# A change to a kernel

A Trainium2 kernel in raw Bass. Each change is traced through the code before it is run; then its result is given, and at the end why.

## The inputs

From the reference program:

~~~python
D_MODEL = 1024
BATCH = 1
SEQ = 256
DEPTH = 2
N_META = 16
N_HEADS = 16
N_KV_HEADS = 4
HEAD_DIM = 64
GROUP = N_HEADS // N_KV_HEADS
WINDOW = 128
BLOCK = 128
ATTN_SCALE = 1.0 / math.sqrt(HEAD_DIM)
Q_DIM = N_HEADS * HEAD_DIM
KV_DIM = N_KV_HEADS * HEAD_DIM
QKV_DIM = Q_DIM + 2 * KV_DIM
NEG_INF = -1e30
NUM_BUCKETS = 32
MAX_EXACT = NUM_BUCKETS // 2
MAX_DISTANCE = 128
RWKV_HEAD = 64
RWKV_HEADS = D_MODEL // RWKV_HEAD
D_DECAY_LORA = 64
D_AAA_LORA = 64
D_GATE_LORA = 160
GN_EPS = 64e-5
D_FF = int(round(8 * D_MODEL / 3 / 256)) * 256
N_EXPERTS = 8
TOP_K = 2
D_FF_EXPERT = 7 * D_MODEL // 2
ALPHA = (2 * DEPTH) ** 0.25
BETA = (8 * DEPTH) ** -0.25
LN_EPS = 1e-5
N_ATTN = (DEPTH + 1) // 2
N_RWKV = DEPTH // 2
kernel_name = "hybrid_swa_sink_rwkv7_moe_deepnorm"
~~~

The reference program's inputs, by name, type and shape:

~~~text
x: float32 [1, 256, 1024]
meta_tokens: float32 [16, 1024]
rel_bias: float32 [32, 16]
ln_mix_g: float32 [2, 1024]
ln_mix_b: float32 [2, 1024]
ln_ffn_g: float32 [2, 1024]
ln_ffn_b: float32 [2, 1024]
attn_w_qkv: float32 [1, 1024, 1536]
attn_b_qkv: float32 [1, 1536]
attn_sinks: float32 [1, 16]
attn_w_o: float32 [1, 1024, 1024]
rwkv_mu: float32 [1, 6, 1024]
rwkv_w0: float32 [1, 1024]
rwkv_w1: float32 [1, 1024, 64]
rwkv_w2: float32 [1, 64, 1024]
rwkv_a0: float32 [1, 1024]
rwkv_a1: float32 [1, 1024, 64]
rwkv_a2: float32 [1, 64, 1024]
rwkv_g1: float32 [1, 1024, 160]
rwkv_g2: float32 [1, 160, 1024]
rwkv_k_k: float32 [1, 1024]
rwkv_k_a: float32 [1, 1024]
rwkv_r_k: float32 [1, 16, 64]
rwkv_w_rkv: float32 [1, 3, 1024, 1024]
rwkv_lnx_g: float32 [1, 1024]
rwkv_lnx_b: float32 [1, 1024]
rwkv_w_o: float32 [1, 1024, 1024]
ffn_w_gu: float32 [1, 1024, 5632]
ffn_w_down: float32 [1, 2816, 1024]
moe_router: float32 [1, 1024, 8]
moe_w_gu: float32 [1, 8, 1024, 7168]
moe_w_down: float32 [1, 8, 3584, 1024]
~~~

## The kernel

This version passes the check below. Parts that the changes do not touch are left out, as marked.

~~~python
from contextlib import ExitStack
import numpy as np
import concourse.bass as bass
from concourse import mybir
from concourse.alu_op_type import AluOpType as ALU
F32, I32 = mybir.dt.float32, mybir.dt.int32
F32R = mybir.dt.float32r
ACT = mybir.ActivationFunctionType
AX = mybir.AxisListType
P = 128
D = 1024
# ... lines 12 to 17 stand in the diff
FT, FTE = D_FF // P, D_FFE // P
ALPHA = 4 ** 0.25
LN_EPS, GN_EPS = 1e-5, 64e-5
DECAY = float(np.exp(-0.5))
NEG = -1e30
TILES = 16
SLOTS = 7
SL_K, SL_V, SL_Q, SL_WO = 0, 1, 2, 6
SL_GU = SL_WO + 4
SL_DN = SL_GU + FT
SL_RKV = SL_DN + FT * KC // TILES
SL_O2 = SL_RKV + 12
SL_MOE = SL_O2 + 4
N_SLABS = SL_MOE
Q_TILES = [(0, 96, 96), (96, 96, 192), (192, 80, 224)]
KEYS = [[(0, 0, N_META), (1, N_META, 96)], [(0, 0, N_META), (1, N_META, 192)], [(0, 0, N_META), (1, 64, T)]]
KN_AT = [0, 97, 290]
KN_ALL = 515
KN_MAX = 225
V_TILES = [[(0, 96)], [(0, 128), (1, 64)], [(2, 128), (3, 96)]]
V_ROWS = [(2, 0, 0, 0, 16), (2, 16, 0, 64, 64), (2, 80, 1, 0, 48), (3, 0, 1, 48, 80), (3, 80, 4, 0, 16)]
UNITS = [(r // 2, 2 * s + r % 2) for s in range(4) for r in range(6)]
KEPT_K, KEPT_V = 4, 7
Q_MAX = 96
LINE = 2 * T - 1
CH = 64
N_CH = 1 + SEQ // CH
START = [0] + [N_META + CH * i for i in range(SEQ // CH)]
TEXT = slice(N_META, T)
LEVELS = [2, 4, 8, 16, 32]
VECS = ["g0", "b0", "g1", "b1", "g2", "b2", "g3", "b3", "mu_r", "mu_k", "mu_v", "mu_w", "mu_a", "mu_g",
        "w0", "a0", "k_k", "k_a", "r_k", "lnx_g", "lnx_b", "b_q"]
VCOL = {n: KC * i for i, n in enumerate(VECS)}
VCOL["b_k"] = KC * len(VECS)
N_VEC = KC * len(VECS) + 2
ON_SCALAR = ("um", "bk", "xm", "sam", "y")
ON_GPSIMD = ("otm", "ttm0", "ttm")
def recurrence_order():
    def halves(names, c, i=0):
        return [(x, c, i, g) for x in names for g in range(2)]
    parts = {}
    for c in range(N_CH):
        more = ["bk"] if c < N_CH - 1 else []
        parts["first", c] = (halves(["b_ra", "k_ra", "l_v"] + more, c),
                             halves(["b_ra", "k_ra", "ttm0", "ttm", "tm0", "tm", "vnat"] + more, c))
        for i in range(len(levels_of(c))):
            both = ("tu", "tut") if i < len(levels_of(c)) - 1 else ("tut",)
            parts["level", c, i] = (halves(["u"], c, i) + [(x, c, i, g) for g in range(2) for x in both],
                                    halves(["otm", "um", "t+"], c, i))
        parts["x", c] = halves(["x"], c), halves(["xm"], c)
        parts["sa", c] = halves(["sa"], c), halves(["sam"], c)
        parts["y", c] = halves(["y"], c), halves(["y"], c)
        for i in range(2):
            parts[f"bonus{i}", c] = [("bonus", c, i, 0)], [("bonus", c, i, 0)]
        parts["s", c] = halves(["s"], c), halves(["st0", "st"], c)
    order = [("first", 0)] + [("level", 0, i) for i in range(len(levels_of(0)))]
    for c in range(N_CH):
        state = [("x", c), ("sa", c)] + ([("y", c)] if c else []) + ([("s", c)] if c < N_CH - 1 else [])
        if c == N_CH - 1:
            state[1:1], state[3:3] = [("bonus0", c)], [("bonus1", c)]
        ahead = []
        if c + 1 < N_CH:
            ahead = [("first", c + 1)] + [("level", c + 1, i) for i in range(len(levels_of(c + 1)))]
        while state or ahead:
            if ahead:
                order.append(ahead.pop(0))
            if state:
                order.append(state.pop(0))
    pe = [x for part in order for x in parts[part][0]]
    steps = [x for part in order for x in parts[part][1]]
    counts = [{x: n + 1 for n, x in enumerate(y)} for y in
              (pe, [x for x in steps if x[0] not in ON_SCALAR + ON_GPSIMD],
               [x for x in steps if x[0] in ON_SCALAR], [x for x in steps if x[0] in ON_GPSIMD])]
    return order, *counts
def tokens_of(c):
    return CH if c else N_META
# ... lines 94 to 100 stand in the diff
R_BANK = [0, 1, 2, 3, 2, 3, 0, 1]
GROUP = 512
QUADS = 4
PIECE = 448
GROUPS = D_FFE // (QUADS * PIECE)
KT = PIECE // 32
OUT_PIECE = D // QUADS
BIG = 2 * QUADS * PIECE
PH = KC // 2
BIG_GU = 2 * GROUPS * PH
BIG_EXPERT = BIG_GU + D_FFE * D // P // BIG
N_BIG = EXPERTS * BIG_EXPERT
BIG_SLOTS = 8
IN_RING = [2, 3, 0, 1]
IN_ARENA, IN_ROWS = 3, 1
CAP = 96
TOKENS = T - N_META
TT = TOKENS // P
PASSES = -(-TOKENS // CAP)
HALF = EXPERTS // 2 * CAP
JOBS = 2 * KC
X_BANK = [4, 5, 0, 1, 2, 3, 6, 7]
RT_LOGITS, RT_SEL, RT_EXP, RT_POS, RT_FLAG, RT_GATES = 1, 8, 10, 11, 13, 19
GN_NORMED, GN_SUM, GN_ROOT = 9, 17, 18
def gn_scaled(k):
    return GN_ROOT + (1 if k == 0 else 2 * k)
def gn_out(k):
    return GN_ROOT + (2 * k + 3 if k < KC - 1 else 2 * KC)
LN_READY = 10
LAST_SCALED = 15
FRONT = 6
ARENA = 28800
SPARE = 2496
NORM_BANK = [4, 4, 0, 4]
BIG_SLOTS_AT, BIG_PUT, BIG_SCATTER = 0, 1, 1
BLK = 32
BLOCKS = CAP // BLK
MASKS = ["low2", "low2T", "upper_eq", "upper"] + [f"off{b}" for b in LEVELS] + ["eye64"]
def build(nc, A, OUT):
    ctx = ExitStack()
    with ctx:
        def sb(name, shape, dtype=F32):
            return ctx.enter_context(nc.sbuf_tensor(name, shape, dtype))
# ... lines 144 to 150 left out
        rstd = sb("rstd", [P, T])
# ... lines 152 to 156 left out
        wc = sb("wc", [P, KC, N_CH])
        flag = ctx.enter_context(nc.sbuf_tensor("flag", [P, 1], I32))
        with nc.sbuf_tensor("arena", [P, ARENA], F32) as arena, nc.sbuf_tensor("spare", [P, SPARE], F32) as spare:
# ... lines 160 to 165 left out
        PS = ctx.enter_context(nc.psum_tensor("PS", [P, 8, 512], F32))
        scratch = nc.dram_tensor("bias_lines", (HEADS, 2 * LINE), F32, kind="Internal").ap()
# ... lines 168 to 176 left out
        to_head = carve(len(MASKS) * CH, KC, 32, memory=spare)
        from_head = carve(len(MASKS) * CH + KC * 32, KC, P, memory=spare)
# ... lines 179 to 182 left out
        def by_group(x):
            return x.rearrange("p (j c) -> p j c", j=4)
# ... lines 185 to 193 left out
        bias = carve(4196, HEADS * KN_ALL)
# ... lines 195 to 200 left out
        rbias = carve(20132, HEADS)
        bv = carve(20148, 256)
        sinks = carve(20404, HEADS)
# ... lines 204 to 207 left out
        def bias_of(t):
            n = Q_TILES[t][2] + 1
            s = HEADS * KN_AT[t]
            return bias[:, s:s + HEADS * n].rearrange("p (h k) -> p h k", h=HEADS)
# ... lines 212 to 222 left out
        kk = carve(6528, KC, T)
# ... lines 224 to 243 left out
        um, otm, xm, sam, st, *vnat = slot
# ... lines 245 to 277 left out
        before = next_of(EXPERTS, EXPERTS)
# ... lines 279 to 300 left out
        stats, mean_var = rstd[:, 0:24].rearrange("p (t c) -> p t c", t=TT), rstd[:, 24:28].rearrange("p (t c) -> p t c", t=TT)
        off_mean, warm = rstd[:, 28:30], rstd[:, 30:31]
# ... lines 303 to 350 left out
        r_kept = sem("r_times_decay_kept")
        rk_steps, rk_set = sem("receptance_times_key"), sem("bonus_terms_set")
        pads = sem("pads_cleared")
        pre_dve, pre_act, pre_pe = sem("prep_vector_steps"), sem("prep_scalar_steps"), sem("prep_sums")
# ... lines 355 to 372 left out
        def moved(j, b, last=False):
            bank, at = out_at(b, last)
            return (y_rows[BLK * b:BLK * (b + 1), OUT_PIECE * j:OUT_PIECE * (j + 1)],
                    PS[BLK * j:BLK * (j + 1), bank, at:at + OUT_PIECE])
# ... lines 377 to 441 left out
        def _(pool):
            pool.dma_start(bv[0:1, :], A["b_v"]).then_inc(s_bv, 16)
            pool.dma_start(sinks[:, :], A["sinks"].broadcast_to([P, HEADS])).then_inc(s_sinks, 16)
# ... lines 445 to 449 left out
            pool.dma_start(scratch, line[0:HEADS, :])\
                .then_inc(s_line_out, 16)
            pool.wait_ge(s_line_out, 16)
            for t, (q0, qn, kn) in enumerate(Q_TILES):
                at = 1
                for s, k0, k1 in KEYS[t]:
                    src = bass.AP(tensor=scratch.tensor, offset=s * LINE + T - q0 - qn + k0,
                                  ap=[[1, qn], [2 * LINE, HEADS], [1, k1 - k0]])
# ... lines 458 to 467 left out
            pool.dma_start(to_head[:, :, :], A["to_head"]).then_inc(s_const, 16)
            pool.dma_start(from_head[:, :, :], A["from_head"]).then_inc(s_const, 16)
# ... lines 470 to 499 left out
            pool.wait_ge(r_kept, 8)
            pool.wait_ge(pre_dve, PRE["st"])
            order, PT, DV, AV, PV = recurrence_order()
            levels_done = []
            for part, c, *level in order:
# ... lines 505 to 519 left out
                elif part == "level":
# ... lines 521 to 527 left out
                elif part == "x" and c:
# ... lines 529 to 543 left out
        def _(pe):
# ... lines 545 to 576 left out
            def keep_clock(n, bank):
                for _ in range(n):
                    mm = pe.matmul(PS[:, bank, 0:P], same_head[:, :], ones_d[:, :], start=True, stop=True)
                return mm
            def layer_norm(l):
# ... lines 582 to 592 left out
                for k in range(KC):
                    pe.wait_ge(ln_act[l], k + 1)
                    for j in range(4):
                        mm = pe.matmul(PS[32 * j:32 * j + 32, 1, 0:n], ones_d[:, 0:32], by_group(sq[:, k, cols])[:, j, :],
# ... lines 597 to 601 left out
                for j in range(4):
                    mm = pe.matmul(PS[:, NORM_BANK[l] + j, 0:n], ones_d[32 * j:32 * j + 1, :], rstd[32 * j:32 * j + 1, 0:n],
# ... lines 604 to 608 left out
            for i in range(3):
                n = min(512, 2 * LINE - 512 * i)
                pe.matmul(PS[0:HEADS, i, 0:n], rbias[0:33, :], onehot[0:33, 512 * i:512 * i + n],
# ... lines 612 to 659 left out
            def transposes(u):
                t, m = UNITS[u]
                qn, parts = Q_TILES[t][1], V_TILES[t]
# ... lines 663 to 665 left out
                for p in range(2):
                    for i, (_, n) in enumerate(parts):
                        at = qn * (len(parts) * p + i)
# ... lines 669 to 671 left out
            def probs_times_values(w):
                t, m = UNITS[2 * w]
                qn, parts = Q_TILES[t][1], V_TILES[t]
# ... lines 675 to 679 left out
                for i, (tile, n) in enumerate(parts):
                    for p in range(2):
                        g = 2 * (m // 4) + p
                        out = PS[64 * p:64 * p + 64, 4 + w % 2, 0:2 * qn].rearrange("p (m q) -> p m q", m=2)
                        mm = pe.matmul(out, vn[0:n, tile, 64 * g:64 * g + 64], prT[0:n, w % 2, p, i, :, 0:qn],
                                       start=i == 0, stop=i == len(parts) - 1)
# ... lines 686 to 704 left out
            for u in range(len(UNITS)):
# ... lines 706 to 714 left out
                if s == 3:
# ... lines 716 to 720 left out
                    elif r == 4:
# ... lines 722 to 742 left out
                    products(2 * j + (SL_GU + f), (SL_GU + f) % 2, P,
                             [(KC * i + k, h_hi[:, k, :], h_lo[:, k, :], PS[:, 2 * f + i, 0:T], k == 0, k == KC - 1)
                              for k in range(KC) for i in range(2)], before=before)
            pe.wait_ge(gu_free, FT + 1)
            linear(SL_DN, 8, FT, lambda k: dh_hi[:, k, :], lambda k: dh_lo[:, k, :], (dense_split, lambda k: k + 1))
            layer_norm(1)
            pe.wait_ge(s_lora1, 16)
            for k in range(KC):
                pe.wait_ge(mixed, k + 1)
                pe.matmul(PS[:, 0, 0:T], lora1[:, k, 128:256], mix_g[:, k, :], start=k == 0, stop=k == KC - 1)
                for q in range(4):
                    mm = pe.matmul(PS[32 * q:32 * q + 32, 1, 0:T], lora1[:, k, 256:288], mix_g[:, k, :],
                                   start=k == 0, stop=k == KC - 1)
            mm.then_inc(l1_ps, 1)
            for k in range(KC):
                pe.wait_ge(mixed, 8 + 2 * (k + 1))
                for p, x in ((0, mix_w), (1, mix_a)):
                    mm = pe.matmul(PS[64 * p:64 * p + 64, 2, 0:T], lora1[:, k, 64 * p:64 * p + 64], x[:, k, :],
                                   start=k == 0, stop=k == KC - 1)
            mm.then_inc(l1_ps, 1)
            def bank_free(i):
                if i >= 8:
                    x = ITEMS[i - 8][0] == "g"
                    pe.wait_ge(g_kept if x else l2_kept,
                               len([0 for y in ITEMS[:i - 7] if (y[0] == "g") == x]))
            pe.wait_ge(s_lora2, 32)
            pe.wait_ge(l1_kept, 2)
            for i, (name, m) in enumerate(ITEMS):
                at = slice(P * m, P * (m + 1))
                if name == "g" and m % 4 == 0:
                    for j in range(4):
                        bank_free(i + j)
                        pe.matmul(PS[:, (i + j) % 8, 0:T], g2[:, 0, P * (m + j):P * (m + j + 1)], hidden[:, 1, :],
                                  start=True, stop=False)
                    for j in range(4):
                        pe.matmul(PS[:, (i + j) % 8, 0:T], g2[32 * j:32 * j + 32, 1, P * (m + j):P * (m + j + 1)],
                                  hidden[32 * j:32 * j + 32, 2, :], start=False, stop=True).then_inc(l2_ps, 1)
                elif name == "w":
                    bank_free(i)
                    bank_free(i + 1)
                    for p in range(2):
                        pe.matmul(PS[:, (i + p) % 8, 0:T], w2a2[64 * p:64 * p + 64, at],
                                  hidden[64 * p:64 * p + 64, 0, :], start=True, stop=True).then_inc(l2_ps, 1)
            def head_rows_of_k():
# ... lines 787 to 803 stand in the diff
                    base = SL_RKV + 4 * i
                    def before(t):
                        m, k = divmod((n - base) * TILES + t, KC)
                        if k == 0:
                            if i == 0:
                                bank_free(len(ITEMS) + m)
                            elif i == 1:
# ... lines 811 to 820 stand in the diff
                    products(n, n % 2, P, [(t, mix_hi[i][:, k, cols], mix_lo[i][:, k, cols],
                                            PS[:, R_BANK[m] if i == 2 else m, cols], k == 0, k == KC - 1)
                                           for t in range(TILES) for m, k in [divmod((n - base) * TILES + t, KC)]],
                             before=before)
                    if i == 2 and n == base:
                        head_rows_of_k()
                    if i == 2 and n == base + 1:
                        norms_of_k()
            def group_norm():
                pe.wait_ge(c_dve, len(DV))
                for m in range(KC):
                    pe.wait_ge(c_act, AV["y", N_CH - 1, 0, m // 4])
                    pe.matmul(PS[:, m, TEXT], mean_head[:, :], r_[:, m, TEXT], start=True, stop=True).then_inc(gn_pe, 1)
                for m in range(KC):
                    pe.wait_ge(gn_act, m + 1)
                    for j in range(4):
                        mm = pe.matmul(PS[32 * j:32 * j + 32, 0, 0:CH], to_head[:, m, :],
                                       by_group(sq[:, m, TEXT])[:, j, :], start=m == 0, stop=m == KC - 1)
                mm.then_inc(gn_pe, 1)
                pe.wait_ge(gn_dve, GN_ROOT)
                for m in range(KC):
                    for j in range(4):
                        mm = pe.matmul(PS[:, 4 + j, CH * m:CH * (m + 1)], from_head[32 * j:32 * j + HEADS, m, :],
                                       rstd[32 * j:32 * j + HEADS, 0:CH], start=True, stop=True)
                    mm.then_inc(gn_pe, 1)
            def per_head(g, b, n_out, width, *pairs, col=0):
                for m in range(4 * g, 4 * g + 4):
                    at = col + CH * (m - 4 * g)
                    for i, (lhsT, rhs) in enumerate(pairs):
                        for p in range(2):
                            mm = pe.matmul(PS[64 * p:64 * p + n_out, b + g, at:at + width],
                                           lhsT(m, p), rhs(m, p), start=i == 0, stop=i == len(pairs) - 1)
                mm.then_inc(c_pe, 1)
            def by_feature(x, c):
                return lambda m, p: x[64 * p:64 * p + 64, m, START[c]:START[c] + tokens_of(c)]
            def rows_of(x, c):
                return lambda m, p: x[64 * p:64 * p + 64, m, START[c]:START[c] + CH]
            def by_token(x, c, width):
                return lambda m, p: x[64 * p:64 * p + tokens_of(c), m, 0:width]
            def with_r_kk(x, c, g, b):
                n = tokens_of(c)
                for m in range(4 * g, 4 * g + 4):
                    out = PS[:, b + g, 2 * CH * (m % 4):2 * CH * (m % 4 + 1)].rearrange("p (k t) -> p k t", k=2)
                    for p in range(2):
# ... lines 865 to 875 left out
            state = lambda m, p: st[64 * p:64 * p + 64, m, :]
# ... lines 877 to 881 left out
            pe.wait_ge(r_kept, 8)
            pe.wait_ge(pre_dve, PRE["st"])
            levels = 0
            for part, c, *level in order:
                n, q = tokens_of(c), c % 2
                last = len(levels_of(c)) - 1
                if part == "first":
                    A, B, K, V = (rows_of(x, c) for x in (kk, a_, k_, v_))
# ... lines 890 to 904 left out
                elif part == "level":
# ... lines 906 to 922 left out
                elif part == "x":
                    pairs = [(by_token(mak[q], c, n), by_token(vnat[q], c, CH))]
                    if c:
                        pairs.append((by_feature(kk, c), state))
                    for g in range(2):
                        dv(g, "vnat", c)
                        if c:
                            dv(g, "st", c - 1)
                            dv(g, "y", c - 1)
                        per_head(g, 4, n, CH, *pairs)
                elif part == "sa":
# ... lines 934 to 937 left out
                elif part == "y":
# ... lines 939 to 947 left out
                elif part[:-1] == "bonus":
# ... lines 949 to 1038 left out
            def scatter(q, e, part):
                pe.wait_ge(yn_split, 2 * q + (part + 1))
                bank = 4 + 2 * part
                at = slice(GROUP * part, GROUP * (part + 1))
                for t in range(TT):
                    to = put[0:CAP, e, P * t:P * (t + 1)]
                    pe.matmul(PS[:, bank + t, :], to, yn_hi[0:CAP, at], start=True, stop=False)
                    mm = pe.matmul(PS[:, bank + t, :], to, yn_lo[0:CAP, at], start=False, stop=True)
                mm.then_inc(scattered, 1)
            def expert(o, q, e):
# ... lines 1049 to 1056 left out
                def gate_or_up(i, w):
                    phase, bank = i // PH, 3 * (i // PH % 2)
# ... lines 1059 to 1067 left out
                    for c in range(2):
                        k = 2 * (i % PH) + c
                        mm = pieces(lambda j, b: PS[quad(j), bank + b, 0:PIECE],
# ... lines 1071 to 1074 left out
                def down(i, w, blocks=range(BLOCKS)):
# ... lines 1076 to 1081 left out
                    for t, parts in tiles.items():
                        g, c = divmod(t, KT)
                        if c == 0 and parts[0][0] == 0:
                            pe.wait_ge(hidT_set, GROUPS * q + (g + 1))
                        mm = pieces(lambda j, b: PS[quad(j), out_at(b, by_block)[0],
                                                    out_at(b, by_block)[1]:out_at(b, by_block)[1] + OUT_PIECE],
                                    lambda b: hid_T[:, g, b, BLK * c:BLK * (c + 1)], parts,
# ... lines 1089 to 1093 left out
                for i in range(BIG_GU if by_block else BIG_EXPERT):
# ... lines 1095 to 1102 left out
                    elif i == BIG_SCATTER:
                        scatter(q - 1, e - 1, 0)
                        scatter(q - 1, e - 1, 1)
                if by_block:
                    for b in range(BLOCKS):
                        for i in range(BIG_GU, BIG_EXPERT):
# ... lines 1109 to 1114 left out
                            elif b == BLOCKS - 1:
# ... lines 1116 to 1133 left out
        def _(act):
# ... lines 1135 to 1147 left out
            def layer_norm(l):
# ... lines 1149 to 1154 left out
                act.activation(rstd[:, 0:n], rstd[:, 0:n], ACT.Sqrt).then_inc(ln_act[l], 1)
# ... lines 1156 to 1207 left out
            def keep_transposed(u):
                t, m = UNITS[u]
                qn, parts = Q_TILES[t][1], V_TILES[t]
                act.wait_ge(pT_ps, u + 1)
                src = PS[:, 2 + u % 2, 0:2 * len(parts) * qn].rearrange("p (b i q) -> p b i q", b=2, i=len(parts))
                for i, (_, n) in enumerate(parts):
# ... lines 1214 to 1252 left out
                for k in ks:
                    act.wait_ge(mixed, 24 + 8 * i + k + 1)
                    act.activation(mix_hi[i][:, k, :], mix[i][:, k, :], ACT.Copy).then_inc(mix_hi_set, 1)
            act.wait_ge(l1_ps, 1)
            act.activation(hidden[:, 1, :], PS[:, 0, 0:T], ACT.Sigmoid)
            act.activation(hidden[:, 2, :], PS[:, 1, 0:T], ACT.Sigmoid).then_inc(l1_kept, 1)
            act.wait_ge(l1_ps, 2)
            act.activation(hidden[0:64, 0, :], PS[0:64, 2, 0:T], ACT.Tanh)
            act.activation(hidden[64:128, 0, :], PS[64:128, 2, 0:T], ACT.Copy).then_inc(l1_kept, 1)
            for i, (name, m) in enumerate(ITEMS):
                if name == "g":
                    continue
                act.wait_ge(l2_ps, i + 1)
                out, bias = (cum, "w0") if name == "w" else (a_, "a0")
                act.activation(out[:, m, :], PS[:, i % 8, 0:T], ACT.Sigmoid, bias=v_of(bias, m)).then_inc(l2_kept, 1)
                if name == "a":
                    round_mix(0, [m])
            for j in range(12):
                n = SL_RKV + j
                if n + 2 < SL_O2:
                    round_slab(n + 2)
                if j < 8:
                    act.wait_ge(slab_used, n + 1)
                    for m in (2 * j % 8, 2 * j % 8 + 1):
                        act.activation((v_, k_)[j // 4][:, m, :], PS[:, m, 0:T], ACT.Copy).then_inc(rkv_kept, 1)
                if j in (0, 1):
                    round_mix(1, range(4 * j, 4 * j + 4))
                if j == 4:
                    act.wait_ge(pre_dve, PRE["scan1"])
                    act.activation(e1[:, :, :], cum[:, :, :], ACT.Exp, scale=-DECAY).then_inc(pre_act, 1)
                if j in (5, 6):
                    round_mix(2, range(4 * (j - 5), 4 * (j - 5) + 4))
                if j == 5:
                    act.wait_ge(pre_act, PRE_A["e1"])
                    act.activation(em[:, :, :], cum[:, :, :], ACT.Exp, scale=DECAY).then_inc(pre_act, 1)
                if j in (6, 7):
                    act.wait_ge(mixed, 48)
                    act.wait_ge(rkv_kept, 8 + 4 * (j - 5))
                    for k in range(4 * (j - 6), 4 * (j - 5)):
                        a = act.activation(z[:, k, :], k_[:, k, :], ACT.Square, scale=v_of("k_k", k))
                    a.then_inc(pre_act, 1)
                if j == 7:
                    for k in range(KC):
                        a = act.activation(kk[:, k, :], k_[:, k, :], ACT.Copy, scale=v_of("k_k", k))
# ... lines 1297 to 1303 stand in the diff
                n, q = tokens_of(c), c % 2
                i = level[0] if level else 0
                at = {"x": 4, "sa": 6, "y": 4, "level": 0, "first": 2}.get(part)
                name = {"x": "x", "sa": "sa", "y": "y", "level": "u", "first": "bk"}.get(part)
                if at is None or part == "first" and c == N_CH - 1:
                    continue
                start = START[c]
                if part == "y":
                    act.wait_ge(rk_set, c)
                for g in range(2):
                    heads = slice(4 * g, 4 * g + 4)
                    act.wait_ge(c_pe, PT[name, c, i, g])
                    rows = PS[:, at + g, 0:256].rearrange("p (m t) -> p m t", m=4)
                    if part == "first":
                        out, rows = bk_nat[q][:, :, heads, :], PS[:, 2 + g, :].rearrange("p (k m t) -> p k m t", k=2, m=4)
                    elif part == "level":
                        out, rows = um[:, heads, 0:n], rows[:, :, 0:n]
                    elif part == "y":
                        out, rows = r_[:, heads, start:start + n], rows[:, :, 0:n]
                    else:
                        out = (xm if part == "x" else sam)[:, heads, :]
                    act.activation(out, rows, ACT.Copy).then_inc(c_act, 1)
                    kept = kept + 1
                if part == "level" and c == N_CH - 1 and i >= 2:
                    act.wait_ge(c_pe, PT["s", N_CH - 2, 0, 1])
                    for j in ((), (), (0, 1), (2,), (3,))[i]:
                        round_quarter(SL_O2, j)
            assert kept == len(AV)
            for m in range(KC):
                act.wait_ge(gn_dve, GN_NORMED + m)
                act.activation(sq[:, m, TEXT], r_[:, m, TEXT], ACT.Square).then_inc(gn_act, 1)
            act.wait_ge(gn_dve, GN_SUM)
            act.activation(rstd[:, 0:CH], rstd[:, 0:CH], ACT.Sqrt).then_inc(gn_act, 1)
            round_slab(SL_O2 + 1)
            for k in range(KC):
                act.wait_ge(gn_dve, gn_out(k))
                act.activation(out_hi[:, k, TEXT], r_[:, k, TEXT], ACT.Copy).then_inc(out_hi_set, 1)
            for n in range(SL_O2 + 2, SL_MOE):
                round_slab(n)
            layer_norm(2)
            def round_rows(o):
                for t in range(TT):
                    act.wait_ge(hn_ps, TT * o + (t + 1))
# ... lines 1347 to 1374 left out
            def round_last_out(o, q):
                act.activation(warm, warm, ACT.Sqrt)
# ... lines 1377 to 1396 left out
            def last_norm():
                act.wait_ge(last_dve, LAST_SCALED - 4)
                act.activation(mean_var[:, :, 1], mean_var[:, :, 1], ACT.Sqrt).then_inc(last_act, 1)
# ... lines 1400 to 1425 left out
        def _(dve):
            class Steps:
# ... lines 1428 to 1433 left out
                def mark(self, ins):
                    self.n = self.n + 1
                    ins.then_inc(self.s, 1)
            tt = lambda o, a, b, op=ALU.mult: dve.tensor_tensor(out=o, in0=a, in1=b, op=op)
            def split_slab(n):
# ... lines 1439 to 1441 left out
                tt(w_lo[:, n % 2, :], ring[:, n % SLOTS, :], w_hi[:, n % 2, :].bitcast(F32), ALU.subtract)\
                    .then_inc(slab_taken, 1)
            def left(lo, x, hi, wait, value, done):
                dve.wait_ge(wait, value)
                tt(lo, x, hi.bitcast(F32), ALU.subtract).then_inc(done, 1)
# ... lines 1447 to 1457 left out
            def layer_norm(l):
# ... lines 1459 to 1462 left out
                for k in range(KC):
                    s.mark(dve.tensor_tensor(out=z[:, k, cols], in0=z[:, k, cols], in1=PS[:, 0, cols], op=ALU.subtract))
                dve.wait_ge(ln_pe[l], 2)
                n, bank = (cols.stop - cols.start) // 4, NORM_BANK[l]
                s.mark(dve.tensor_scalar(rstd[:, 0:n], PS[:, 1, 0:n], LN_EPS, 1.0 / D ** 2, ALU.add, ALU.mult))
                dve.wait_ge(ln_act[l], 9)
                s.step(dve.reciprocal(rstd[:, 0:n], rstd[:, 0:n]))
                dve.wait_ge(ln_pe[l], 3)
                for k in range(KC):
                    s.mark(dve.scalar_tensor_tensor(out=by_group(z[:, k, cols]), in0=by_group(z[:, k, cols]),
                                                    scalar=v_of(f"g{l}", k), in1=PS[:, bank:bank + 4, 0:n],
# ... lines 1474 to 1484 left out
            for i in range(3):
                n = min(512, 2 * LINE - 512 * i)
                dve.wait_ge(s_line_ps, i + 1)
                dve.tensor_copy(line[0:HEADS, 512 * i:512 * i + n], PS[0:HEADS, i, 0:n]).then_inc(s_line, 1)
# ... lines 1489 to 1493 left out
            def biased(u):
# ... lines 1495 to 1504 left out
                sc.mark(dve.tensor_reduce(out=mn[0:qn, u % 4, :], in_=pr[0:qn, u % 4, :, 0:kn + 1], axis=AX.X, op=ALU.min))
# ... lines 1506 to 1516 left out
            for u, (t, m) in enumerate(UNITS):
# ... lines 1518 to 1522 left out
                nr.step(dve.reciprocal(rden[0:qn, :], den[0:qn, u % 4, :]))
# ... lines 1524 to 1539 left out
            for f in range(FT):
# ... lines 1541 to 1544 left out
                tt(gu[:, :], sg[:, :], PS[:, 2 * (f % 2), 0:T]).then_inc(dense_gate, 1)
                dve.wait_ge(dense_gate, f + 1)
                tt(dh[:, f % 2, :], gu[:, :], PS[:, 2 * (f % 2) + 1, 0:T]).then_inc(gu_free, 1)
# ... lines 1548 to 1554 left out
            def shift(k):
                dve.wait_ge(ln_act[1], LN_READY + k)
                tt(z[:, k, 1:T], h[:, k, 0:T - 1], h[:, k, 1:T], ALU.subtract)
                s.mark(dve.tensor_scalar(z[:, k, 0:1], h[:, k, 0:1], -1.0, None, ALU.mult))
# ... lines 1559 to 1563 left out
                left(mix_lo[i][:, k, :], mix[i][:, k, :], mix_hi[i][:, k, :], mix_hi_set, 8 * i + k + 1, mix_split)
            def keep_gate(m):
                i = ITEMS.index(("g", m))
                dve.wait_ge(l2_ps, i + 1)
                dve.tensor_copy(g_[:, m, :], PS[:, i % 8, 0:T]).then_inc(g_kept, 1)
            shift(0)
            for k in range(KC):
                if k + 1 < KC:
                    shift(k + 1)
                dve.wait_ge(xx_steps, k + 1)
                mixture(mix_g, "mu_g", k)
            for k in range(KC):
                mixture(mix_w, "mu_w", k)
                mixture(mix_a, "mu_a", k)
            for k in range(KC):
                mixture(mix[0], "mu_v", k)
            split_slab(SL_RKV + 1)
            for m in range(4):
                keep_gate(m)
            for k in range(2):
                split_mix(0, k)
            for m in range(4, 8):
                keep_gate(m)
            for k in range(2, KC):
                split_mix(0, k)
            s = Steps(pre_dve)
            flat = lambda x: x.rearrange("p a b -> p (a b)")
            def pre(name, ins):
                s.step(ins)
                assert s.n == PRE[name], name
            def keep_r(m):
                dve.wait_ge(pre_act, PRE_A["e1"])
                dve.memset(r_[:, m, 0:N_META], 0.0)
                tt(r_[:, m, TEXT], PS[:, R_BANK[m], TEXT], e1[:, m, TEXT]).then_inc(r_kept, 1)
            pre("omk", dve.tensor_scalar(omk, vec[:, VCOL["k_a"]:VCOL["k_a"] + KC], -1.0, 1.0, ALU.mult, ALU.add))
            pre("restart", dve.memset(restart[:, :, :], 1.0))
            for c in range(N_CH):
                i = dve.memset(restart[:, :, START[c]:START[c] + 1], 0.0)
            pre("starts", i)
            for j in range(12):
                n = SL_RKV + j
                if j == 8:
                    dve.wait_ge(slab_used, n + 1)
# ... lines 1607 to 1613 stand in the diff
                if j in (0, 1):
                    for k in range(4 * j, 4 * j + 4):
                        mixture(mix[1], "mu_k", k)
                if j in (1, 2):
                    for k in range(4 * (j - 1), 4 * j):
                        split_mix(1, k)
                if j in (2, 3):
                    dve.wait_ge(l2_kept, 16)
                    for k in range(4 * (j - 2), 4 * (j - 1), 2):
                        i = dve.tensor_tensor_scan(flat(cum[:, k:k + 2, :]), flat(restart), flat(cum[:, k:k + 2, :]),
                                                   0.0, ALU.mult, ALU.add)
                    pre(f"scan{j - 2}", i)
                if j in (4, 5):
                    for k in range(4 * (j - 4), 4 * (j - 4) + 4):
                        mixture(mix[2], "mu_r", k)
                if j in (5, 6):
                    for k in range(4 * (j - 5), 4 * (j - 4)):
                        split_mix(2, k)
                if j == 6:
                    dve.wait_ge(pre_act, PRE_A["em"])
                    pre("a_em", tt(a_[:, :, :], a_[:, :, :], em[:, :, :]))
                if j == 7:
                    for k in range(KC):
                        i = dve.tensor_scalar(em[:, k, :], em[:, k, :], omk[:, k:k + 1], None, ALU.mult)
                    pre("em_omk", i)
                    for k in range(KC):
                        i = dve.scalar_tensor_tensor(out=em[:, k, :], in0=a_[:, k, :], scalar=v_of("k_a", k),
                                                     in1=em[:, k, :], op0=ALU.mult, op1=ALU.add)
# ... lines 1642 to 1658 stand in the diff
                        t = START[c] + tokens_of(c)
                        i = tt(kk[:, :, START[c] + 1:t], kk[:, :, START[c] + 1:t], e1[:, :, START[c]:t - 1])
                    pre("kk_e1", i)
                    pre("wc", dve.tensor_copy(wc[:, :, 0:N_CH - 1], e1[:, :, N_META - 1:START[N_CH - 1]:CH]))
                if j > 9:
                    dve.wait_ge(slab_used, n + 1)
                    keep_r(2 * j - 16)
                    keep_r(2 * j - 15)
            dve.wait_ge(r_kept, 8)
            pre("st", dve.memset(st[:, :, :], 0.0))
            order, PT, DV, AV, PV = recurrence_order()
            steps = []
            gn = Steps(gn_dve)
            def gated_bonus(i):
                dve.wait_ge(c_dve, DV["bonus", N_CH - 1, i, 0])
                for m in range(4 * i, 4 * i + 4):
                    gn.mark(dve.scalar_tensor_tensor(out=z[:, m, TEXT], in0=z[:, m, TEXT], scalar=v_of("lnx_b", m),
                                                     in1=g_[:, m, TEXT], op0=ALU.add, op1=ALU.mult))
            def step(ins):
                ins.then_inc(c_dve, 1)
                steps.append(ins)
            def begin():
                if len(steps) > 1:
                    dve.wait_ge(c_dve, len(steps) - 1)
            def mask(name, n):
                i = MASKS.index(name)
                return masks[:, i:i + 1, 0:n].broadcast_to([P, KC // 2, n])
            for part, c, *level in order:
                n, q = tokens_of(c), c % 2
                i = level[0] if level else 0
                def both(product, out, a, b=None, op=ALU.mult, width=n):
                    for g in range(2):
                        one(g, product, out, a, b, op, width)
                def one(g, product, out, a, b=None, op=ALU.mult, width=n):
                    def half(x):
                        if isinstance(x, int):
                            return PS[:, x + g, 0:256].rearrange("p (m t) -> p m t", m=4)[:, :, 0:width]
                        return x if x.shape[1] == KC // 2 else x[:, 4 * g:4 * g + 4, 0:width]
                    if product:
                        dve.wait_ge(c_pe, PT[product, c, i, g])
                    begin()
                    step(dve.tensor_copy(half(out), half(a)) if b is None else tt(half(out), half(a), half(b), op))
                if part == "first":
                    at = MASKS.index("upper_eq")
                    wide = [P, 2, KC // 2, n]
                    for x, out, b in (("b_ra", b_ra[q], 0), ("k_ra", k_ra[q], 2)):
                        for g in range(2):
                            dve.wait_ge(c_pe, PT[x, c, 0, g])
                            begin()
                            step(tt(out[:, :, 4 * g:4 * g + 4, 0:n],
# ... lines 1709 to 1716 left out
                elif part == "level":
                    kinds = slice(0, 2) if i < len(levels_of(c)) - 1 else slice(1, 2)
                    for g in range(2):
# ... lines 1720 to 1722 left out
                        step(tt(t, t, PS[:, 2 + g, :].rearrange("p (k m t) -> p k m t", k=2, m=4)[:, kinds, :, 0:n],
# ... lines 1724 to 1727 left out
                elif part[:-1] == "bonus":
# ... lines 1729 to 1731 left out
                    step(tt(z[:, 4 * i:4 * i + 4, TEXT], PS[:, 0:4, TEXT], v_[:, 4 * i:4 * i + 4, TEXT]))
                    gated_bonus(i)
                elif part == "s":
                    both("s", st, st, 6, ALU.add, width=CH)
                    both(None, st, st, wc[:, :, c:c + 1].broadcast_to([P, KC, CH]), width=CH)
            assert len(steps) == len(DV)
            for m in range(KC):
                dve.wait_ge(gn_pe, m + 1)
                gn.mark(tt(r_[:, m, TEXT], r_[:, m, TEXT], PS[:, m, TEXT], ALU.subtract))
            dve.wait_ge(gn_pe, KC + 1)
            gn.mark(dve.tensor_scalar(rstd[:, 0:CH], PS[:, 0, 0:CH], 1.0 / HD, GN_EPS, ALU.mult, ALU.add))
            assert gn.n == GN_SUM
            dve.wait_ge(gn_act, KC + 1)
            gn.mark(dve.reciprocal(rstd[:, 0:CH], rstd[:, 0:CH]))
            def scale(k):
                dve.wait_ge(gn_pool, k + 1)
                dve.wait_ge(gn_pe, 2 * KC + 1)
                gn.mark(dve.scalar_tensor_tensor(out=by_group(r_[:, k, TEXT]), in0=by_group(gated_y[:, k, TEXT]),
# ... lines 1750 to 1756 left out
            for k in range(KC):
# ... lines 1758 to 1760 left out
                gn.mark(tt(r_[:, k, TEXT], r_[:, k, TEXT], z[:, k, TEXT], ALU.add))
# ... lines 1762 to 1771 left out
            s.mark(dve.tensor_copy(logits_T, PS[0:EXPERTS, 6, TEXT]))
# ... lines 1773 to 1777 left out
            s.step(tt(cmp_b[:, :, :, :], other, own, ALU.is_equal))
            s.step(tt(cmp_b[:, :, :, :], cmp_b[:, :, :, :], before[:, :, :].unsqueeze(1).broadcast_to(four)))
            s.step(tt(cmp_a[:, :, :, :], other, own, ALU.is_gt))
            s.step(tt(cmp_a[:, :, :, :], cmp_a[:, :, :, :], cmp_b[:, :, :, :], ALU.add))
# ... lines 1782 to 1786 left out
            s.step(tt(ex[:, :, :], lg[:, :, :], top[:, :].unsqueeze(2).broadcast_to(two), ALU.subtract))
            assert s.n == RT_EXP
            def split_rows(o, t):
                dve.wait_ge(hn_hi_set, TT * o + (t + 1))
                two_banks = lambda x: x.rearrange("p (b c) -> p b c", b=2)
                tt(two_banks(hn_lo[:, t, :]), PS[:, 2 * t:2 * t + 2, :], two_banks(hn_hi[:, t, :]).bitcast(F32),
                   ALU.subtract).then_inc(hn_split, 1)
            def build_picks(first, half):
                four = [P, TT, EXPERTS // 2, CAP]
                at = slice(4 * half, 4 * half + 4)
                tt(pick[:, :, at, :], first.unsqueeze(1).unsqueeze(1).broadcast_to(four),
# ... lines 1798 to 1817 left out
            s.step(tt(gates[:, :, :], ex[:, :, :], sel[:, :, :]))
            s.step(dve.tensor_reduce(out=top[:, :], in_=gates[:, :, :], axis=AX.X, op=ALU.add))
            s.step(dve.reciprocal(top[:, :], top[:, :]))
            s.step(tt(gates[:, :, :], gates[:, :, :], top[:, :].unsqueeze(2).broadcast_to(two)))
            s.step(dve.tensor_copy(gates_hl[:, :, 0, :], gates[:, :, :]))
            s.step(tt(gates_hl[:, :, 1, :], gates[:, :, :], gates_hl[:, :, 0, :].bitcast(F32), ALU.subtract))
            assert s.n == RT_GATES
            def keep_slot_gates(o):
# ... lines 1826 to 1829 left out
                tt(slot_gate[0:CAP, :], slot_gate[0:CAP, :], PS[0:CAP, 4, EXPERTS:at * EXPERTS:at], ALU.add)\
# ... lines 1831 to 1854 left out
            def add_out(q, part):
                dve.wait_ge(scattered, 2 * q + (part + 1))
                for t in range(TT):
                    at = z_rows[:, t, GROUP * part:GROUP * (part + 1)]
                    tt(at, at, PS[:, 4 + 2 * part + t, :], ALU.add).then_inc(zsum[3], 1)
            def expert(o, q, e):
# ... lines 1861 to 1866 left out
                for g in range(GROUPS):
                    dve.wait_ge(gated, GROUPS * q + (g + 1))
                    tt(hid, hid, PS[:, 0:BLOCKS, 0:PIECE]).then_inc(gate_used, 1)
                    dve.wait_ge(gate_used, GROUPS * q + (g + 1))
                    dve.wait_ge(big_used, BIG_EXPERT * q + 2 * PH * (g + 1))
                    tt(hid, hid, PS[:, 3:3 + BLOCKS, 0:PIECE]).then_inc(rows_set, 1)
# ... lines 1873 to 1894 left out
            for half in range(2):
                dve.wait_ge(scattered, 2 * (EXPERTS - 1) + (half + 1))
                for t in range(TT):
                    at = z_rows[:, t, GROUP * half:GROUP * (half + 1)]
                    s.mark(tt(at, at, PS[:, 4 + 2 * half + t, :], ALU.add))
                for t in range(TT):
# ... lines 1901 to 1904 left out
                    else:
                        s.mark(ins)
            for t in range(TT):
# ... lines 1908 to 1910 left out
                else:
                    s.mark(ins)
# ... lines 1913 to 1915 left out
            s.mark(dve.scalar_tensor_tensor(out=first_rows, in0=first_rows, scalar=mean_var[:, 0, 0:1], in1=gb[:, 0, first_at],
                                            op0=ALU.subtract, op1=ALU.mult))
            dve.wait_ge(last_act, 1)
            s.step(dve.reciprocal(mean_var[:, :, 1], mean_var[:, :, 1]))
# ... lines 1920 to 1924 left out
            for c in range(1, 4):
                t, at = last_part(c)
                dve.wait_ge(last_act, c + 1)
                s.step(tt(z_rows[:, t, at], z_rows[:, t, at], gb[:, 0, at]))
                tt(z_rows[:, t, at], z_rows[:, t, at], gb[:, 1, at], ALU.add).then_inc(last_out_set, 1)
# ... lines 1930 to 1946 left out
def constants():
# ... lines 1948 to 1964 left out
    before = np.broadcast_to((np.arange(8)[None, :] < np.arange(8)[:, None]).astype(np.float32), (P, 8, 8))
# ... lines 1966 to 1969 left out
    to_head = np.zeros((P, KC, 32), np.float32)
    from_head = np.zeros((P, KC, P), np.float32)
    for m in range(KC):
        to_head[i, m, 2 * m + i // 64] = 1.0
        for j in range(4):
            from_head[32 * j + 2 * m + i // 64, m, i] = 1.0
    return {"to_head": to_head, "from_head": from_head, "places": places, "onehot": onehot.reshape(33, 2 * LINE), "squares": squares, "masks": masks,
# ... lines 1977 to 1979 left out
def layout(x, meta_tokens, rel_bias, ln_mix_g, ln_mix_b, ln_ffn_g, ln_ffn_b, attn_w_qkv, attn_b_qkv, attn_sinks,
# ... lines 1981 to 1988 left out
    parts = [slabs_of(tiles_of(wk)), v_slab, slabs_of(tiles_of(wq)), slabs_of(tiles_of(attn_w_o[0][feats])),
             slabs_of(gate_up_tiles(ffn_w_gu[0])), slabs_of(tiles_of(ffn_w_down[0]))]
    parts += [slabs_of(tiles_of(rwkv_w_rkv[0, i])) for i in (2, 1, 0)] + [slabs_of(tiles_of(rwkv_w_o[0]))]
# ... lines 1992 to 2005 left out
    return {
        "h0": h0.T.reshape(KC, P, T).transpose(1, 0, 2),
        "slabs": np.concatenate(parts, 0),
        "moe": np.concatenate(moe, 0),
        "vecs": np.concatenate([chunked(v) for v in vecs], 1),
        "rel_bias": np.concatenate([rel_bias[:, order], np.full((1, HEADS), NEG, np.float32)], 0),
# ... lines 2012 to 2029 left out
~~~

## The check

Each version is built for the chip and then run in the instruction-level simulator with its race detector on. The run must end, and the outputs must be finite and agree with the reference within bounds. A version can fail by a data race, a semaphore race, a deadlock, NaN or inf, wrong values, a read of memory that it has not written, or a refusal by the build. The simulator fills memory that was never written with NaN and refuses most reads of bytes that still belong to an earlier tile.

## Change 1, to the kernel above

~~~diff
--- before.py
+++ after.py
@@ -12,6 +12,7 @@
 KC = D // P
 N_META, SEQ = 16, 256
 T = N_META + SEQ
+QT = T // 4
 HEADS, KV_HEADS, HD = 16, 4, 64
 WINDOW = 128
 D_FF, D_FFE, EXPERTS = 2816, 3584, 8
@@ -94,7 +95,7 @@
 def levels_of(c):
     return [b for b in LEVELS if b < tokens_of(c)]
 PRE = {n: i + 1 for i, n in enumerate(["omk", "restart", "starts", "scan0", "scan1", "a_em", "em_omk", "k_em",
-                                       "sums", "root", "k", "kk0", "kk1", "kk2", "a", "kk_e1", "wc", "st"])}
+                                       "sums", "root", "k", "kk0", "kk1", "a", "kk_e1", "wc", "st"])}
 PRE_A = {n: i + 1 for i, n in enumerate(["e1", "em", "square0", "square", "kk", "sqrt"])}
 ITEMS = [(x, m) for names, ms in (("wa", (0, 1)), ("g", (0, 1, 2, 3)), ("wa", (2, 3)), ("g", (4, 5, 6, 7)),
                               ("wa", (4, 5, 6, 7))) for m in ms for x in names]
@@ -787,17 +788,18 @@
                 pe.wait_ge(pre_act, PRE_A["square"])
                 pe.wait_ge(rkv_kept, 16)
                 for m in range(KC):
-                    mm = pe.matmul(PS[0:HEADS, 7, 0:T], to_head[:, m, 0:HEADS], z[:, m, :], start=m == 0, stop=m == KC - 1)
+                    for j in range(4):
+                        mm = pe.matmul(PS[32 * j:32 * j + 32, 7, 0:QT], to_head[:, m, :], by_group(z[:, m, :])[:, j, :],
+                                       start=m == 0, stop=m == KC - 1)
                 mm.then_inc(pre_pe, 1)
             def norms_of_k():
                 pe.wait_ge(pre_dve, PRE["root"])
                 pe.wait_ge(r_kept, 2)
-                for m in range(6):
-                    pe.matmul(PS[:, (4 + m) % 8, 0:T], from_head[0:HEADS, m, :], rstd[0:HEADS, :], start=True, stop=True)
-                for m in range(6, KC):
-                    for i in range(2):
-                        mm = pe.matmul(PS[:, 4 + 2 * (m - 6) + i, T:T + T // 2], from_head[0:HEADS, m, :],
-                                       rstd[0:HEADS, T // 2 * i:T // 2 * (i + 1)], start=True, stop=True)
+                for m in range(KC):
+                    bank, at = (4, QT * m) if m < KC - 1 else (0, T)
+                    for j in range(4):
+                        mm = pe.matmul(PS[:, bank + j, at:at + QT], from_head[32 * j:32 * j + HEADS, m, :],
+                                       rstd[32 * j:32 * j + HEADS, 0:QT], start=True, stop=True)
                 mm.then_inc(pre_pe, 1)
             for i in range(3):
                 for n in range(SL_RKV + 4 * i, SL_RKV + 4 * (i + 1)):
@@ -811,10 +813,8 @@
                                 pe.wait_ge(rkv_kept, m + 1)
                             elif m < 4:
                                 pe.wait_ge(rkv_kept, 8 + m + 1)
-                            elif m < 6:
-                                pe.wait_ge(r_kept, m - 1)
                             else:
-                                pe.wait_ge(pre_dve, PRE["kk1"])
+                                pe.wait_ge(r_kept, m - 1 if m < 6 else m - 5)
                         if m == 0:
                             pe.wait_ge(mix_split, 8 * i + k + 1)
                     cols = TEXT if i == 2 else slice(0, T)
@@ -1297,7 +1297,7 @@
                     a.then_inc(pre_act, 1)
                 if j == 8:
                     act.wait_ge(pre_dve, PRE["sums"])
-                    act.activation(rstd[0:HEADS, :], rstd[0:HEADS, :], ACT.Sqrt).then_inc(pre_act, 1)
+                    act.activation(rstd[:, 0:QT], rstd[:, 0:QT], ACT.Sqrt).then_inc(pre_act, 1)
             order, PT, DV, AV, PV = recurrence_order()
             kept = 0
             for part, c, *level in order:
@@ -1607,7 +1607,7 @@
                     keep_r(0)
                     keep_r(1)
                     dve.wait_ge(pre_pe, 1)
-                    s.mark(dve.tensor_scalar(rstd[0:HEADS, :], PS[0:HEADS, 7, 0:T], 1e-24, None, ALU.max))
+                    s.mark(dve.tensor_scalar(rstd[:, 0:QT], PS[:, 7, 0:QT], 1e-24, None, ALU.max))
                     assert s.n == PRE["sums"]
                 if n + 2 < SL_O2:
                     split_slab(n + 2)
@@ -1642,17 +1642,16 @@
                     pre("k_em", i)
                 if j == 8:
                     dve.wait_ge(pre_act, PRE_A["sqrt"])
-                    pre("root", dve.reciprocal(rstd[0:HEADS, :], rstd[0:HEADS, :]))
+                    pre("root", dve.reciprocal(rstd[:, 0:QT], rstd[:, 0:QT]))
                     pre("k", tt(k_[:, :, :], k_[:, :, :], em[:, :, :]))
                 if j == 9:
                     dve.wait_ge(slab_used, n + 1)
                     keep_r(2)
                     keep_r(3)
                     dve.wait_ge(pre_pe, 2)
-                    s.mark(tt(kk[:, 0:4, :], kk[:, 0:4, :], PS[:, 4:8, 0:T]))
-                    s.mark(tt(kk[:, 4:6, :], kk[:, 4:6, :], PS[:, 0:2, 0:T]))
-                    parts = kk[:, 6:8, :].rearrange("p m (i t) -> p (m i) t", i=2)
-                    pre("kk2", tt(parts, parts, PS[:, 4:8, T:T + T // 2]))
+                    parts = kk[:, 0:KC - 1, :].rearrange("p m (j t) -> p m j t", j=4)
+                    s.mark(tt(parts, parts, PS[:, 4:8, 0:QT * (KC - 1)].rearrange("p j (m t) -> p m j t", t=QT)))
+                    pre("kk1", tt(by_group(kk[:, KC - 1, :]), by_group(kk[:, KC - 1, :]), PS[:, 0:4, T:T + QT]))
                     pre("a", dve.scalar_tensor_tensor(out=a_[:, :, :], in0=a_[:, :, :], scalar=-1.0, in1=kk[:, :, :],
                                                       op0=ALU.mult, op1=ALU.mult))
                     for c in range(N_CH):
~~~

### Trace

1. The diff, in order.
   - `QT = T // 4`: T = 272, so QT = 68.
   - `PRE` loses "kk2"; semaphore `pre_dve`.
   - `head_rows_of_k`: sums move from `PS[0:16, 7, 0:272]` to four 32-partition column tiles, bank 7, columns 0:68.
   - `norms_of_k`: m = 0..6 go to banks 4..7 at column 68m; m = 7 goes to banks 0..3 at columns 272:340.
   - `before(t)` for the receptance: m = 6, 7 wait for `r_kept` instead of `pre_dve` at "kk1".
   - Scalar square root, vector max and reciprocal: `rstd[:, 0:68]` on 128 partitions instead of `rstd[0:16, :]`.
   - Vector products into `kk`: three instructions become two, reading banks 4..7 and then banks 0..3.

2. `PRE` counts. The new j == 9 code runs one `s.mark` (kk0), then `pre("kk1", …)`, then `pre("a", …)`. The list holds "kk0", "kk1", "a" in that order, so the assertion in `pre` agrees. "sums", "root" and "k" keep their places. In the printed lines the only consumer of "kk1" was the removed PE wait. This closes.

3. Sums. For j = 0..3 the output is `PS[32j:32j+32, 7, 0:68]`, with `to_head[:, m, :]` 32 columns wide and `by_group(z[:, m, :])[:, j, :]` 68 wide. Start partitions are 0, 32, 64 and 96, which suit column tiles. The j matmuls at m = 0 set `start` in different quadrants. The Trainium skill's PSUM page says a first matmul clears bits only on the bank × quadrants it writes, so the interleaved groups do not clear one another.
   Are all 128 partitions written? Yes: 4 × 32. `to_head` columns 16..31 are zero by `np.zeros((P, KC, 32))`, so the padding rows hold 0, then 1e-24, then 1e-12 after the root and 1e12 after the reciprocal. All are finite, and the next matmul reads only rows 32j..32j+15. This closes.

4. `rstd`. Max writes `rstd[:, 0:68]`, Sqrt waits "sums", the reciprocal waits `PRE_A["sqrt"]`, and PE waits "root". Every byte read by `rstd[32j:32j+16, 0:68]` was written under that chain. `from_head[32j + 2m + …, m, i] = 1.0` is set for each j, and the DMA fills the whole tile. The operands both start at partition 32j, matching a row tile. This closes.

5. `norms_of_k` extents. First trip m = 0: banks 4..7, columns 0:68. Middle m = 3: columns 204:272. m = 6: columns 408:476, below 512. Last m = 7: `bank, at = (0, 272)`, so banks 0, 1, 2, 3 at columns 272:340. Each output fits one bank, and the four j matmuls of an m use different banks, so different row tiles in a given m do not share one. Across m, bank 4 + j always belongs to row tile j. Banks 4..7 were last read as key results, covered by the earlier `rkv_kept` 16 wait; the sums in bank 7 were read before "root". These close.

6. Vector operands. `parts` is [128, 7, 4, 68]; the PSUM view `p j (m t) -> p m j t` is also [128, 7, 4, 68] with steps 68, 512, 1. The second instruction is [128, 4, 68] on both sides. Each has one PSUM input and fp32 SBUF output. Index check: element (m, j, t) meets bank 4 + j at 68m + t, which is token 68j + t. The values are right. This closes.

7. Who else uses banks 2 and 3 when m = 7 of the norms is written? `R_BANK = [0, 1, 2, 3, 2, 3, 0, 1]`: receptance m = 2, 3 land in banks 2, 3 during slab base + 1. `norms_of_k` runs just after that slab, guarded by "root" and `pe.wait_ge(r_kept, 2)`. Value 2 means `keep_r(0)` and `keep_r(1)`, banks 0 and 1 only.
   On the vector queue after "root" comes "k", then at j == 9 `dve.wait_ge(slab_used, n + 1)`, `keep_r(2)`, `keep_r(3)`, which read `PS[:, 2, TEXT]` and `PS[:, 3, TEXT]`. They need only the slab, not the norms; `dve.wait_ge(pre_pe, 2)` follows them.
   So PE writes bank 2 columns 272:340 and VectorE reads bank 2 columns 16:272 with no order either way. The old list used banks 4, 5, 6, 7, 0, 1 and columns past T in 4..7, never 2 or 3.

8. Do the disjoint columns save it? The bytes differ: TEXT ends at 272 and the norms start at 272. But the Trainium skill's PSUM page says a TensorE write and a VectorE access to one bank × quadrant at once collide even at disjoint columns, and that guarding must be by bank × quadrant. Both accesses cover all four quadrants. This is a bank conflict. On values alone there is no damage from `start`: groups m = 2, 3 are complete, and only bits are cleared.

9. The reverse direction. After the norms PE continues with slab base + 2: m = 4 into bank 2 needs `r_kept` 3, m = 5 into bank 3 needs 4. Vector order is `keep_r(2)`, `keep_r(3)`, wait `pre_pe` 2, kk0, then kk1 reading `PS[:, 0:4, 272:340]`. `r_kept` 4 is reached before kk0 even starts, so PE can fill banks 2 and 3 while kk1 reads them.
   m = 6 and 7 now wait for `r_kept` ≥ 1 and 2, already met; they write banks 0 and 1 columns 16:272 with nothing ordering them after kk1. The dropped wait on "kk1" was the one that ordered them. Their `start` clears bits, not data, so kk1 would still read right bytes if no collision occurred.
   The kk0 instruction is long (7 × 272 = 1904 elements), so kk1 comes well after PE is free to start m = 4.

10. Deadlock. The edit removes a PE wait on the vector engine and adds none: `r_kept` 1 and 2 precede the norms anyway. Semaphore counts (`pre_pe` 1 and 2, `pre_act`) keep their steps. Nothing hangs.

11. Weighing. Values, counts, shapes and initialisation close. The open fault is that the norms of m = 7 share banks 2 and 3 with `keep_r(2)` and `keep_r(3)`, and kk1's reads share banks 0..3 with receptance m = 4..7, none of it ordered. The first met is PE's write of banks 2, 3 against `keep_r`; the second is m = 4, 5 against kk1. The bytes are disjoint, so a detector that compares bytes alone would let it pass; one that applies the bank rule stops it. The forecast is a PSUM bank conflict, reported as a data race.

Verdict before the run: it fails with a data race (chance of passing: 36 in 100).

### Result

The version failed with a data race.

~~~text
PsumBankConflict: PSUM bank conflict (core 0): DVE READ(PS) and the earlier PE WRITE(PS) both use PSUM bank 2, partitions 0-31, and nothing orders them: the earlier instruction is PE instruction #3006 and engine DVE is only synchronized with PE instructions through #2975.
Prior Instruction I-3092 :  PE Matmult out=[dt.float32@PS_set+1296:[[4096, 128], [1, 68]]] in=[dt.float32@rstd_set+17408:[[272, 16], [1, 68]], dt.float32@spare_set+161536:[[2496, 16], [1, 128]]] start_tensor_calc=True stop_tensor_calc=True tile_size=(32, 128) tile_position=(64, 0) 
Current Instruction I-21012 : DVE TensorTensor out=[dt.float32@arena_set+560:[[28800, 128], [1, 256]]] in=[dt.float32@PS_set+1040:[[4096, 128], [1, 256]], dt.float32@arena_set+17968:[[28800, 128], [1, 256]]] op=AluOpType.mult  update:S[r_times_decay_kept]++1
~~~

## Trying a fix

Steps 7 to 9 found it. PE's PS+1296 is bank 2, column 272, tile_position (64, 0): m = 7, j = 2 of the norms. DVE's PS+1040 is `keep_r(2)`. The norms need `r_kept` 4, and receptance m = 4 to 7 need "kk1", guarding both directions by bank.

~~~diff
--- before.py
+++ after.py
@@ -795,5 +795,5 @@
             def norms_of_k():
                 pe.wait_ge(pre_dve, PRE["root"])
-                pe.wait_ge(r_kept, 2)
+                pe.wait_ge(r_kept, 4)
                 for m in range(KC):
                     bank, at = (4, QT * m) if m < KC - 1 else (0, T)
@@ -815,5 +815,5 @@
                                 pe.wait_ge(rkv_kept, 8 + m + 1)
                             else:
-                                pe.wait_ge(r_kept, m - 1 if m < 6 else m - 5)
+                                pe.wait_ge(pre_dve, PRE["kk1"])
                         if m == 0:
                             pe.wait_ge(mix_split, 8 * i + k + 1)
~~~

With `r_kept` 4 all four banks are read before the norms write them, and "kk1" follows the last read of them before m = 4. The new risk is a cycle, but `keep_r(3)` needs only the finished slab: the message shows DVE synchronized through #2975, just before the norms' first matmul, as #3006 is their thirty-first. "kk1" needs only the norms. A fault hidden behind this one, in left-out lines, is the remaining doubt. Chance of passing: 90 in 100.

The patched version passed the check.

The pass confirms that the two waits together satisfy the check; neither was run alone, and the patched version was not run on a chip. The fault is cured and the four-tile norms stay. The first wait orders more than the conflict asks: m = 0 to 6 of the norms write banks 4 to 7, yet also wait for `r_kept` 4. The second also puts receptance m ≥ 4 after kk0. "Needs only the finished slab" is false: `keep_r` also has `dve.wait_ge(pre_act, PRE_A["e1"])`. "Needs only the norms" leaves out kk0.

## Why change 1 failed

The rule is the message's, and the Trainium skill's PSUM page agrees: a TensorE write and a VectorE read in one bank × quadrant at once raise an error even at disjoint columns, and the reader mostly gets wrong data. The kernel would meet this on a chip whenever the two accesses overlap in time.

Before the change the norms used banks 4 to 7, 0 and 1. `r_kept` 2 covered banks 0 and 1, and banks 2 and 3 stayed free for `keep_r(2)` and `keep_r(3)`.

The trace in hindsight. The forecast was right, decided by steps 7 and 8, which name this very pair. Step 10's "adds none" is false: the edit puts `pe.wait_ge(r_kept, m - 1 if m < 6 else m - 5)` on m = 6 and 7, values 1 and 2, already met. Step 7's "need only the slab" omits `dve.wait_ge(pre_act, PRE_A["e1"])` inside `keep_r`. The result settles step 11's doubt: the checker goes by bank.

Step 9's second fault, kk1 reading banks 0 to 3 against receptance m = 4 to 7, was not run on its own, and the body of `products` is left out. The patched version closes it with `pe.wait_ge(pre_dve, PRE["kk1"])` for m ≥ 4.

To carry over. When a change moves matmul outputs into spare columns of other PSUM banks, list every VectorE or ScalarE access to those banks and check a wait for each by bank × quadrant, whatever the columns.
